# A change to a kernel

A Trainium2 kernel in raw Bass. Each change is traced through the code before it is run; then its result is given, and at the end why.

## The inputs

From the reference program:

~~~python
D_MODEL = 2048
BATCH = 1
SEQ = 256
DEPTH = 1
GRID_W = 64
CTX_LEN = 256
HEAD_DIM = 128
NA_HEADS = 8
RET_HEADS = 8
NA_WIDTH = NA_HEADS * HEAD_DIM
RET_WIDTH = RET_HEADS * HEAD_DIM
MIX_WIDTH = NA_WIDTH + RET_WIDTH
WIN_ROWS = 8
WIN_COLS = 16
RET_CHUNK = 128
ROPE_BASE = 10000.0
N_EXPERTS = 16
EXPERT_FF = 1024
CAPACITY_FACTOR = 2
N_MOD = 6
EPS = 1e-6
NEG_INF = -1e30
KV_COLS = 2 * NA_WIDTH + 2 * RET_WIDTH
IN_COLS = KV_COLS + NA_WIDTH + 2 * RET_WIDTH
LAT_SPLITS = (NA_WIDTH, 2 * NA_WIDTH, 2 * NA_WIDTH + RET_WIDTH, KV_COLS, KV_COLS + NA_WIDTH, KV_COLS + NA_WIDTH + RET_WIDTH)
CTX_KV_SPLITS = (NA_WIDTH, 2 * NA_WIDTH, 2 * NA_WIDTH + RET_WIDTH)
CTX_Q_SPLITS = (NA_WIDTH, NA_WIDTH + RET_WIDTH)
kernel_name = 'hybrid_natten_retention_ecmoe_dit_block'
_drawn_inputs = setup_inputs
def setup_inputs(seed: int = 0) -> dict:
    key = jax.random.key(seed)
    ks = jax.random.split(key, 24)
    f32 = jnp.float32
    def nrm(k, shape, scale):
        return jax.random.normal(k, shape, f32) * scale
    gamma0 = 1.0 - 2.0 ** (-5.0 - jnp.arange(RET_HEADS, dtype=f32))
    decay_logit = jnp.log(gamma0) - jnp.log1p(-gamma0)
    return {
        'x': nrm(ks[0], (BATCH, SEQ, D_MODEL), 1.0),
        'c': nrm(ks[1], (BATCH, D_MODEL), 1.0),
        'ctx': nrm(ks[2], (BATCH, CTX_LEN, D_MODEL), 1.0),
        'c_ctx': nrm(ks[3], (D_MODEL,), 1.0),
        'w_mod': nrm(ks[4], (DEPTH, D_MODEL, N_MOD * D_MODEL), 0.5 * D_MODEL ** -0.5),
        'b_mod': nrm(ks[5], (DEPTH, N_MOD * D_MODEL), 0.02),
        'norm_mix_w': 1.0 + nrm(ks[6], (DEPTH, D_MODEL), 0.02),
        'norm_ffn_w': 1.0 + nrm(ks[7], (DEPTH, D_MODEL), 0.02),
        'w_in': nrm(ks[8], (DEPTH, D_MODEL, IN_COLS), D_MODEL ** -0.5),
        'na_rpb': nrm(ks[9], (DEPTH, NA_HEADS, 2 * WIN_ROWS - 1, 2 * WIN_COLS - 1), 0.1),
        'ret_decay_fwd': decay_logit[None] + nrm(ks[10], (DEPTH, RET_HEADS), 0.1),
        'ret_decay_bwd': decay_logit[None] + nrm(ks[11], (DEPTH, RET_HEADS), 0.1),
        'ret_gn_w': 1.0 + nrm(ks[12], (DEPTH, RET_WIDTH), 0.02),
        'w_out': nrm(ks[13], (DEPTH, MIX_WIDTH, D_MODEL), MIX_WIDTH ** -0.5),
        'w_router': nrm(ks[14], (DEPTH, D_MODEL, N_EXPERTS), D_MODEL ** -0.5),
        'w_gate': nrm(ks[15], (DEPTH, N_EXPERTS, D_MODEL, EXPERT_FF), D_MODEL ** -0.5),
        'w_up': nrm(ks[16], (DEPTH, N_EXPERTS, D_MODEL, EXPERT_FF), D_MODEL ** -0.5),
        'w_down': nrm(ks[17], (DEPTH, N_EXPERTS, EXPERT_FF, D_MODEL), EXPERT_FF ** -0.5),
        'final_norm_w': 1.0 + nrm(ks[18], (D_MODEL,), 0.02),
    }
def setup_inputs(seed=0):
    import zlib
    import numpy as np
    out = dict(_drawn_inputs(seed))
    spreads = {}
    factors = {'b_mod': 3.121,
     'norm_mix_w': 8.0,
     'norm_ffn_w': 8.0,
     'na_rpb': 25.631,
     'ret_gn_w': 8.0,
     'final_norm_w': 8.061}
    for name, (base, spread) in spreads.items():
        noise = np.random.default_rng([zlib.crc32(name.encode()), seed]).standard_normal(out[name].shape)
        drawn = base * np.exp(spread * noise) if base else spread * noise
        out[name] = __import__('jax').numpy.asarray(drawn.astype(out[name].dtype))
    for name, factor in factors.items():
        out[name] = (out[name] * factor).astype(out[name].dtype)
    return out
~~~

## The kernel

This version passes the check below. Parts that the changes do not touch are left out, as marked.

~~~python
from contextlib import ExitStack
import concourse.bass as bass
import numpy as np
from concourse import mybir
F32 = mybir.dt.float32
F32R = mybir.dt.float32r
BF16 = mybir.dt.bfloat16
ALU = mybir.AluOpType
ACT = mybir.ActivationFunctionType
AX_X = mybir.AxisListType.X
P = 128
D = 2048
KC = D // P
SEQ = 256
# ... lines 15 to 23 left out
COL = {"kn": 0, "vn": 1024, "kr": 2048, "vr": 3072, "qn": 4096, "qr": 5120, "gr": 6144}
BLOCKS = [(kind, g) for fam in (("kn", "qn", "vn"), ("kr", "qr", "vr", "gr")) for g in range(2) for kind in fam]
NB = len(BLOCKS)
NO = D // 512
MOD_BEFORE = 8
PAIRED = 2
# ... lines 30 to 36 stand in the diff
MOD_SUMS[6, KC - 1] = ASIDE
MOD_FINISH = {((b, k + 1) if k + 1 < KC else (b + 1, 0)): i for (b, k), i in MOD_SUMS.items()}
# ... lines 39 to 44 stand in the diff
def ffn_dims(k):
    return slice(P * k, P * k + P)
def is_direct(b):
    return b < NB and BLOCKS[b][0] in ("kn", "qn")
def tiles_of(b):
    return 4 if b < NB and (BLOCKS[b][0][0] in "kv" or is_direct(b)) else 2
def place(b, k):
    return 2 * k + b if b < PAIRED else CHUNKS * b + k
def step_at(n):
    return (n % 2, n // 2) if n < CHUNKS * PAIRED else divmod(n, CHUNKS)
def bank_of(b, t):
    if b == 1:
        return 4 + t % 2
# ... lines 58 to 63 stand in the diff
    items = []
    for i in range(MOD_BEFORE):
        for q in range(4):
            items.append(("mod", i, q))
# ... lines 68 to 77 left out
def busy_until(item):
    kind, b, q = item
    if kind == "mod" and b < MOD_BEFORE:
        return 4 * b - (5 if q < 2 else 3)
    if kind == "mod":
        b, k = MOD_STEPS[KC * (b - MOD_BEFORE) + 2 * q + 1]
        return place(b, k)
    return place(b, 4 * q + 3) - AHEAD
def host_constants():
# ... lines 87 to 91 left out
    ident = np.eye(P)
# ... lines 93 to 105 left out
    small = np.concatenate([ident] + cos + sin + [slots, stack, sel], 1)
    spread = np.concatenate([np.tile(ident[:, 32 * e:32 * e + 32], (1, 4)) for e in range(4)], 1)
# ... lines 108 to 119 left out
def build(nc, x, x_cols, cond, w_mod_a, w_mod_b, b_row, w_in, rpb, w_out,
# ... lines 121 to 134 left out
    mh = at("mh", 64, [KC, SEQ], F32R)
    ml = at("ml", 80, [KC, SEQ], F32R)
# ... lines 137 to 145 left out
    mixT = at("mixT", 128, [KC, SEQ])
# ... lines 147 to 159 left out
    tmp = at("tmp", 172, [4, 512])
# ... lines 161 to 166 left out
    ropet = at("ropet", 184, [512])
# ... lines 168 to 201 left out
    ident = small[:, 0:128]
# ... lines 203 to 226 left out
    bank = [es.enter_context(nc.psum_tensor(f"bank{i}", [P, 512], F32)) for i in range(8)]
# ... lines 228 to 251 left out
    mod_small, mod_add, a_ready = sem("mod_small"), sem("mod_add"), sem("a_ready")
    lg_act, lg_dve = sem("lg_act"), sem("lg_dve")
    u_aff, uh_ok, ul_ok = sem("u_aff"), sem("uh_ok"), sem("ul_ok")
    hi_split, lo_split, chunk_used, tile_done = sem("hi_split"), sem("lo_split"), sem("chunk_used"), sem("tile_done")
    ev_act, ev_dve, roped = sem("ev_act"), sem("ev_dve"), sem("roped")
    kq_turned, kq_act, kq_dve = sem("kq_turned"), sem("kq_act"), sem("kq_dve")
    na_score, na_biased, na_exp, na_norm = sem("na_score"), sem("na_biased"), sem("na_exp"), sem("na_norm")
    na_turned, na_pt, na_out, na_mix = sem("na_turned"), sem("na_pt"), sem("na_out"), sem("na_mix")
# ... lines 260 to 263 left out
    ret_turned, ret_mix_a, ret_mix_d = sem("ret_turned"), sem("ret_mix_a"), sem("ret_mix_d")
    mh_ok, ml_ok = sem("mh_ok"), sem("ml_ok")
# ... lines 266 to 305 left out
    before = {}
# ... lines 307 to 311 left out
    def wait_projected(eng, b, t):
        if t == tiles_of(b) - 1 or b == 1:
            eng.wait_ge(chunk_used, place(b, KC - 1) + 1)
        else:
            eng.wait_ge(tile_done, n_tile[b] + t + 1)
    kq_blocks = [b for b in range(NB) if BLOCKS[b][0] in ("kr", "qr")]
    n_kq = {b: sum(tiles_of(i) for i in kq_blocks if i < b) for b in kq_blocks}
# ... lines 319 to 321 left out
    def wait_turned_read(eng, m):
        for b in kq_blocks:
            if n_kq[b] <= m < n_kq[b] + tiles_of(b):
                if BLOCKS[b][0][0] == "k":
                    eng.wait_ge(kq_dve, n_kk[b] + m - n_kq[b] + 1)
                else:
                    eng.wait_ge(kq_act, n_qq[b] + m - n_kq[b] + 1)
# ... lines 329 to 357 left out
    def _(sp):
        for j in range(4):
            sp.dma_start(xnT[:, 4 * j:4 * j + 4, :].rearrange("p k t -> p (k t)"), x_cols[j]).then_inc(tok_in[j], 16)
        for n, (kind, b, q) in enumerate(items):
            if fill[n] > 16:
# ... lines 363 to 365 left out
                elif k0 == "mod":
                    sp.wait_ge(mod_mac, KC * (b0 - MOD_BEFORE) + 2 * q0 + 2)
                else:
                    sp.wait_ge(lo_split, place(b0, 4 * q0 + 3) + 1)
            if kind == "mod" and b < MOD_BEFORE:
                src = w_mod_a[b, q]
            elif kind == "mod":
                src = w_mod_b[b - MOD_BEFORE, q]
            else:
                src = w_in[b, q] if b < NB else w_out[b - NB, q]
            sp.dma_start(slot_buf(slot[n]), src).then_inc(ring_full[slot[n]], 16)
        def expert_item(e, i, at_):
            d = moe_pairs[at_ % RING]
            src = (w_gate, w_up, w_down)[i // 4][bass.ds(e, 1), i % 4]
            sp.dma_start(pair_buf(d), src.rearrange("a p n -> (a p) n")).then_inc(ring_full[2 * d], 16)
# ... lines 381 to 383 left out
        sp.wait_ge(chunk_used, CHUNKS * NB)
# ... lines 385 to 388 left out
        for i in ring_items[:RING]:
# ... lines 390 to 394 left out
            if d == 4:
                sp.wait_ge(chunk_used, CHUNKS * (NB + NO))
# ... lines 397 to 429 left out
    def _(pe):
        mm = nc.tensor.matmul
        def mod_item(i, q):
            if i >= 2 and q == 0:
                pe.wait_ge(mod_add, i - 1)
            wait_item(pe, ("mod", i, q))
            w = slot_buf(slot[item_at["mod", i, q]]).rearrange("p (k c) -> p k c", k=4)
            for quad in range(4):
                last = mm(bank[6 + i % 2][32 * quad:32 * quad + 32, :], csT[:, 4 * q + quad, :],
                          w[:, quad, :], start=q == 0, stop=q == 3)
            last.then_inc(mod_item_used, 1)
        def mod_sums(i):
            if i < MOD_BEFORE:
                if i == 0:
                    pe.wait_ge(consts_in, 16)
                pe.wait_ge(part_act, i + 1)
                for j in range(4):
                    last = mm(bank[6 + i % 2][:, 2 * j:2 * j + 2], part[:, i % 2, P * j:P * j + P], sel, start=True, stop=True)
            else:
                pe.wait_ge(mod_mac, KC * (i - MOD_BEFORE + 1))
                pe.wait_ge(mod_add, i)
                acc = mod_acc(i)
                for half in range(2):
                    if (i - 4) // 2 in (2, 5):
                        quad = 2 * (i % 2) + half
                        last = mm(bank[7][32 * quad:32 * quad + 1, :], ones[:, 0:1], acc[:, 512 * half:512 * half + 512], start=True, stop=True)
                    else:
                        for i2 in range(4 * half, 4 * half + 4):
                            last = mm(bank[7][:, 2 * i2:2 * i2 + 2], acc[:, ffn_dims(i2)], ones[:, 0:2], start=True, stop=True)
            last.then_inc(mod_small, 1)
        def project(b, k, tiles=None):
            cidx = place(b, k)
            if b == 0:
                pe.wait_ge(ul_ok, k + 1)
            if b == NB:
                pe.wait_ge(ml_ok, k + 1)
            pe.wait_ge(lo_split, cidx + 1)
            wh, wl = whl[:, cidx % (AHEAD + 1), 0, :], whl[:, cidx % (AHEAD + 1), 1, :]
            hi, lo = (uh, ul) if b < NB else (mh, ml)
            for t in range(tiles_of(b)) if tiles is None else tiles:
                if k == 0 and before[b, t]:
                    wait_evacuated(pe, *before[b, t])
                ps = bank[bank_of(b, t)][:, :]
                cols = slice(P * t, P * t + P)
                if is_direct(b):
                    n = SEQ if BLOCKS[b][0] == "qn" else 2 * SEQ
                    to = ps[:, query_cols(b, t)] if BLOCKS[b][0] == "qn" else ps
                    shared = b == 1
                    mm(to, wh[:, cols], hi[:, k, 0:n], start=k == 0 and not (shared and t >= 2), stop=False)
                    mm(to, wl[:, cols], hi[:, k, 0:n], start=False, stop=False)
                    last = mm(to, wh[:, cols], lo[:, k, 0:n], start=False, stop=k == KC - 1 and not (shared and t < 2))
                else:
                    mm(ps, hi[:, k, cols], wh, start=k == 0, stop=False)
                    mm(ps, hi[:, k, cols], wl, start=False, stop=False)
                    last = mm(ps, lo[:, k, cols], wh, start=False, stop=k == KC - 1)
                if t == tiles_of(b) - 1:
# ... lines 486 to 501 stand in the diff
            if u == 0:
                wait_evacuated(pe, 3 * g + 1, 2)
                wait_evacuated(pe, 3 * g + 1, 3)
            if n >= 2:
                pe.wait_ge(na_biased, n - 1)
            hh, qt = u // 2, u % 2
            mm(bank[4 + u % 2][:, :], qT[:, hh, P * qt:P * qt + P], kT[:, hh, :], start=True, stop=True).then_inc(na_score, 1)
        def na_turn(g, u):
# ... lines 510 to 513 left out
            for kt in range(4):
                last = nc.tensor.transpose(bank[6][:, P * kt:P * kt + P], pb[:, u % 2, P * kt:P * kt + P], ident)
            last.then_inc(na_turned, 1)
        def na_values(g, u):
            hn = 4 * g + u // 2
            pe.wait_ge(na_pt, 8 * g + u + 1)
            if u == 1:
                wait_evacuated(pe, 3 * g + 2, 2)
                wait_evacuated(pe, 3 * g + 2, 3)
                pe.wait_ge(mod_add, sums_by(3 * g + 3, 8))
            if hn:
                pe.wait_ge(na_mix, hn)
# ... lines 526 to 529 left out
        def ret_scores(g, hh):
            n = 4 * g + hh
            if hh == 0:
# ... lines 533 to 536 left out
            for kt in range(4):
                last = mm(bank[4 + kt // 2][:, SEQ * (kt % 2):SEQ * (kt % 2) + SEQ], kT[:, hh, P * kt:P * kt + P],
                          qT[:, hh, :], start=True, stop=True)
            last.then_inc(ret_score, 1)
        def ret_values(g, hh):
            n = 4 * g + hh
            pe.wait_ge(ret_masked, n + 1)
            if hh == 0:
# ... lines 545 to 548 left out
            if hh == 1:
                pe.wait_ge(mod_add, sums_by(9 + 4 * g, 9))
            for it in range(2):
                for kt in range(4):
                    last = mm(bank[6 + hh % 2][:, P * it:P * it + P], pT[:, hh % 2, kt, P * it:P * it + P],
                              vv[:, kt, P * hh:P * hh + P], start=kt == 0, stop=kt == 3)
            last.then_inc(ret_out, 1)
        def ret_turn(g):
            pe.wait_ge(ret_gated, g + 1)
            pe.wait_ge(mod_add, sums_by(10 + 4 * g, 8))
            for hh in range(4):
                for it in range(2):
                    last = nc.tensor.transpose(bank[6 + hh // 2][:, SEQ * (hh % 2) + P * it:SEQ * (hh % 2) + P * it + P],
                                               pb[:, it, P * hh:P * hh + P], ident)
            last.then_inc(ret_turned, 1)
        def row_on_all(m, quad, dst):
            return mm(dst, ones[32 * quad:32 * quad + 1, :], mrow[32 * quad:32 * quad + 1, m, :], start=True, stop=True)
# ... lines 566 to 570 left out
        def pair(k):
            for b in range(PAIRED):
                project(b, k)
# ... lines 574 to 582 left out
        mod_item(0, 0)
        mod_item(0, 1)
        pe.wait_ge(diag_ok, 1)
        mm(bank[4][:, :], ones[:, :], diag, start=True, stop=True).then_inc(rstd_pe, 1)
        mod_item(0, 2)
        mod_item(0, 3)
        keep_clock(2)
        mod_sums(0)
        keep_clock(10)
        pair(0)
        for i in range(1, MOD_BEFORE):
            mod_item(i, 0)
            mod_item(i, 1)
            if i >= 2:
# ... lines 597 to 605 stand in the diff
            if cb:
                pe.wait_ge(ht_act, cb)
                pe.wait_ge(ht_dve, cb)
            for t in range(2):
                pe.wait_ge(h_ready, 2 * cb + (2 if cb == NO - 1 else t + 1))
                for i in range(4):
                    k = 4 * cb + i
                    bk = bank[(0 if cb == NO - 1 else 6) + i // 2]
                    last = nc.tensor.transpose(bk[:, SEQ * (i % 2) + P * t:SEQ * (i % 2) + P * t + P],
                                               h[:, t, ffn_dims(k)], ident)
            last.then_inc(h_turned, 1)
        def router_chunks(j):
            if j == 0:
                pe.wait_ge(row_act, 4)
                pe.wait_ge(a_ready, MOD_BEFORE + 1)
# ... lines 621 to 626 left out
        for b in range(PAIRED, NB + NO):
            for k in range(KC):
                if b < NB + NO - 1 or k < KC - LAST:
                    project(b, k)
                elif k == KC - LAST:
                    for t in range(2):
                        for kl in range(KC - LAST, KC):
                            project(b, kl, (t,))
                prev = b - 1
                if (b, k) in MOD_SUMS:
                    n_mixed = 4 * sum(1 for nb in NA_BLOCKS if nb < b or (nb, KC - 1) == (b, k))
                    if n_mixed:
                        pe.wait_ge(na_mix, n_mixed)
                    if (b, k) == (8, 6):
                        wait_turned_read(pe, n_kq[7] + 1)
                    mod_sums(MOD_SUMS[b, k])
                if prev in kq_blocks and 4 <= k < 4 + tiles_of(prev):
                    turn_tile(prev, k - 4)
# ... lines 645 to 652 left out
                if b in RET_BLOCKS:
                    g = RET_BLOCKS[b]
# ... lines 655 to 658 left out
                if prev in RET_BLOCKS and k == 8:
                    ret_turn(RET_BLOCKS[prev])
# ... lines 661 to 808 left out
    def _(act):
        a = nc.scalar.activation
        links = [0]
        def link(ins):
            links[0] += 1
            ins.then_inc(act_link, 1)
            act.wait_ge(act_link, links[0])
# ... lines 816 to 826 left out
        def decay_logs():
            act.wait_ge(lg_dve, 1)
            link(a(lg[:, 1, :], lg[:, 0, :], ACT.Exp, scale=-1.0))
            a(lg[:, 2, :], lg[:, 1, :], ACT.Ln, bias=1.0).then_inc(lg_act, 1)
        def mod_part(i):
# ... lines 832 to 834 left out
            a(part[:, i % 2, :], bank[6 + i % 2][:, :], ACT.Copy).then_inc(part_act, 1)
        def split(b, k):
# ... lines 837 to 839 left out
            if cidx > AHEAD:
                act.wait_ge(chunk_used, cidx - AHEAD)
            n = item_at["w", b, k // 4]
            a(whl[:, cidx % (AHEAD + 1), 0, :], slot_buf(slot[n])[:, 512 * (k % 4):512 * (k % 4) + 512], ACT.Copy).then_inc(hi_split, 1)
        def evacuate(b):
            kind = BLOCKS[b][0][0]
            for t in range(0, tiles_of(b), 2):
                wait_projected(act, b, t)
                if is_direct(b):
                    if b >= 3:
                        act.wait_ge(na_score, 8)
                    if kind == "k":
                        a(kT[:, t, :], bank[bank_of(b, t)][:, :], ACT.Copy).then_inc(ev_act, 1)
                    else:
# ... lines 854 to 864 stand in the diff
                    if kind == "g" and BLOCKS[b][1]:
                        act.wait_ge(ret_gated, 1)
                    if kind == "v" and b == 5:
                        act.wait_ge(na_out, 4)
# ... lines 869 to 872 left out
                a(dst, bank[bank_of(b, t)][:, :], ACT.Copy).then_inc(ev_act, 1)
        def query_tile(b, t):
            act.wait_ge(kq_turned, n_kq[b] + t + 1)
            src = bank[6 + (n_kq[b] + t) % 2][:, :].rearrange("p (h n) -> p h n", h=4)
            a(qT[:, :, P * t:P * t + P], src, ACT.Copy, scale=SCALE).then_inc(kq_act, 1)
# ... lines 878 to 882 left out
        def na_keep(g, u):
            act.wait_ge(na_turned, 8 * g + u + 1)
            src = bank[6][:, :].rearrange("p (k n) -> p k n", k=4)
            a(pT[:, (u // 2) % 2, :, P * (u % 2):P * (u % 2) + P], src, ACT.Copy).then_inc(na_pt, 1)
        def na_mixed(g, u):
            hn = 4 * g + u // 2
            act.wait_ge(na_out, hn + 1)
            a(mixT[:, hn, :], bank[7][:, 0:SEQ], ACT.Copy).then_inc(na_mix, 1)
# ... lines 891 to 899 left out
        def ret_keep(g, hh):
            n = 4 * g + hh
            act.wait_ge(ret_out, n + 1)
            if hh == 0 and g:
                act.wait_ge(ret_turned, 1)
            src = bank[6 + hh % 2][:, 0:SEQ].rearrange("p (t e) -> p t e", t=2)
            a(pb[:, :, P * hh:P * hh + P], src, ACT.Copy).then_inc(ret_kept, 1)
        def ret_mixed(g, half):
            act.wait_ge(ret_turned, g + 1)
            hn = 8 + 4 * g + 2 * half
            a(mixT[:, hn, :], bank[6 + half][:, 0:SEQ], ACT.Copy, scale=gnc[:, hn - 8:hn - 7]).then_inc(ret_mix_a, 1)
        def ahead(cidx):
            b, k = step_at(cidx)
            split(b, k)
            if b == 0:
                if k % 2 == 0:
                    act.wait_ge(a_ready, k // 2 + 1)
                act.wait_ge(normed, k + 1)
                link(a(xnT[:, k, SEQ:512], xnT[:, k, SEQ:512], ACT.Identity, scale=acol[:, 1, k:k + 1],
# ... lines 919 to 935 stand in the diff
                act.wait_ge(ml_ok, KC)
            a(hTT[:, 4 * cb:4 * cb + 2, :], bank[0 if cb == NO - 1 else 6][:, :].rearrange("p (k n) -> p k n", k=2),
              ACT.Copy).then_inc(ht_act, 1)
        mod_part(0)
        ahead(0)
        for i in range(1, MOD_BEFORE):
            for n in range(4 * i - 3, 4 * i):
                ahead(n)
            mod_part(i)
            ahead(4 * i)
        ahead(CHUNKS * PAIRED - 3)
        ahead(CHUNKS * PAIRED - 2)
        for m in range(2):
            act.dma_start(mrow[0:P:32, m, :], b_row[m]).then_inc(rows_in, 16)
        ahead(CHUNKS * PAIRED - 1)
        ahead(CHUNKS * PAIRED)
        evacuate(0)
        ahead(CHUNKS * PAIRED + 1)
        for b in range(PAIRED, NB + NO):
            prev = b - 1
# ... lines 956 to 964 stand in the diff
                    decay_logs()
                if b == 2 and k == 1:
                    act.dma_start(bias[:, :, :, :].rearrange("p h s c -> p (h s c)"),
                                  rpb.rearrange("p h s c -> p (h s c)")).then_inc(bias_in, 16)
                if b == 3 and k == 1:
                    act.dma_start(decay[:, :], k_decay).then_inc(decay_in, 16)
                if prev in kq_blocks and BLOCKS[prev][0][0] == "q" and 4 <= k < 6:
                    query_tile(prev, k - 4)
# ... lines 973 to 979 left out
                        na_mixed(g, k - 7)
                if b + 1 in RET_BLOCKS and k == 12:
                    gamma_powers(4 * RET_BLOCKS[b + 1])
                if b in RET_BLOCKS:
# ... lines 984 to 990 stand in the diff
                    act.wait_ge(ev_act, n_even[prev] + 1)
                    a(gg[:, :, :], gg[:, :, :], ACT.Silu).then_inc(gate_act, 1)
                if b == NB and k == 2:
                    act.wait_ge(chunk_used, CHUNKS * NB)
# ... lines 995 to 1003 left out
                if b >= NB and k == 9:
# ... lines 1005 to 1008 left out
                    a(part[:, cb % 2, :], bank[4 + cb % 2][:, :], ACT.Copy).then_inc(row_act, 1)
                if b > NB and k == 5:
                    keep_stream(b - NB - 1)
                if b > NB and k in (3, 4):
                    cb, t = b - 1 - NB, k - 3
                    act.wait_ge(h_ready, 2 * cb + t + 1)
                    a(tmp[:, t, :], h[:, t, 512 * cb:512 * cb + 512], ACT.Square,
                      accum_out=ss[:, 4 * t + cb:4 * t + cb + 1]).then_inc(h_sq, 1)
        for t in range(2):
            act.wait_ge(h_ready, 2 * NO - 1 + t)
            a(tmp[:, t, :], h[:, t, 1536:2048], ACT.Square, accum_out=ss[:, 4 * t + 3:4 * t + 4]).then_inc(h_sq, 1)
# ... lines 1020 to 1023 left out
        act.wait_ge(chunk_used, CHUNKS * (NB + NO))
        for cb in range(4):
            act.wait_ge(row_bc, NO + cb + 1)
            a(m5[:, 512 * cb:512 * cb + 512], bank[6 + cb % 2][:, :], ACT.Copy).then_inc(row_act, 1)
        with act.Fori(0, 4) as g:
            act.wait_ge(og_pe, g + 1)
            a(tg[:, :], bank[5][:, SEQ:2 * SEQ], ACT.Copy).then_inc(tg_ok, 1)
            for ei in range(4):
                for m in range(2):
# ... lines 1033 to 1035 left out
                    a(gup[:, 2 * m, :], bank[2 * m][:, :], ACT.Copy).then_inc(gu_act, 1)
# ... lines 1037 to 1039 left out
        for i in range(8):
            cb, t = i // 2, i % 2
            act.wait_ge(comb_add, E * 8 - 8 + i + 2)
            a(tmp[:, t, :], h[:, t, 512 * cb:512 * cb + 512], ACT.Square,
# ... lines 1044 to 1048 left out
        a(h2n[:, 0, 0:1024], h2n[:, 0, 0:1024], ACT.Copy, scale=rs[:, 0:1]).then_inc(f_out_a, 1)
    @block.vector
    def _(dve):
        v = nc.vector
        links = [0]
        def link(ins):
            links[0] += 1
            ins.then_inc(dve_link, 1)
            dve.wait_ge(dve_link, links[0])
        for j in range(4):
            dve.wait_ge(squares, j + 1)
            link(v.tensor_tensor(sq[:, j, 0:1024], sq[:, j, 0:1024], sq[:, j, 1024:2048], ALU.add))
            v.tensor_tensor(stat[:, j, :], sq[:, j, 0:512], sq[:, j, 512:1024], ALU.add).then_inc(folded, 1)
        dve.wait_ge(token_sq, 4)
        v.tensor_scalar(rs[:, 4:8], bank[5][:, 0:4], 1.0 / D, EPS, ALU.mult, ALU.add).then_inc(mean_sq, 1)
# ... lines 1064 to 1073 left out
        def decay_logs(last):
            if last:
                dve.wait_ge(lg_act, 1)
                link(v.tensor_scalar(lg[:, 0, :], decs, 0.0, None, ALU.min))
                v.tensor_tensor(lg[:, 3, :], lg[:, 0, :], lg[:, 2, :], ALU.subtract).then_inc(lg_dve, 1)
# ... lines 1079 to 1081 left out
        def mod_finish(i):
            dve.wait_ge(mod_small, i + 1)
            m = (i - 4) // 2
            if i < MOD_BEFORE:
                for mi in range(2):
                    last = v.tensor_tensor(modc[:, mi, 2 * i:2 * i + 2, :],
                                           bank[6 + i % 2][:, 4 * mi:4 * mi + 4].rearrange("p (k c) -> p k c", c=2),
                                           bcol[:, mi, 2 * i:2 * i + 2].unsqueeze(2).broadcast_to([P, 2, 2]), ALU.add)
                last.then_inc(mod_add, 1)
            elif m in (2, 5):
                if i == MOD_BEFORE:
                    dve.wait_ge(rows_in, 32)
                for half in range(2):
                    r = 32 * (2 * (i % 2) + half)
                    last = v.tensor_tensor(mrow[r:r + 1, m // 3, :], mrow[r:r + 1, m // 3, :], bank[7][r:r + 1, :], ALU.add)
                last.then_inc(mod_add, 1)
            else:
                mi = m - 1
                k0 = 8 * (i % 2)
                v.tensor_tensor(modc[:, mi, k0:k0 + 8, :], bank[7][:, 0:16].rearrange("p (k c) -> p k c", c=2),
                                bcol[:, mi, k0:k0 + 8].unsqueeze(2).broadcast_to([P, 8, 2]), ALU.add).then_inc(mod_add, 1)
        def mod_multiply(i, k):
# ... lines 1104 to 1112 left out
            else:
                dve.wait_ge(mod_mac, KC * (i - MOD_BEFORE) + k)
                ins = v.scalar_tensor_tensor(out=acc, in0=w, scalar=csT[:, k, 0:1], in1=acc, op0=ALU.mult, op1=ALU.add)
            ins.then_inc(mod_mac, 1)
        def norm_scale(i):
            dve.wait_ge(mod_add, i + 1)
            ks = slice(2 * i, 2 * i + 2)
            for c in range(2):
                last = v.scalar_tensor_tensor(out=acol[:, c, ks], in0=modc[:, 1, ks, c], scalar=1.0,
                                              in1=nmc[:, ks], op0=ALU.add, op1=ALU.mult)
            last.then_inc(a_ready, 1)
            dve.wait_ge(a_ready, i + 1)
        def split(b, k):
# ... lines 1126 to 1128 left out
            v.tensor_tensor(whl[:, cidx % (AHEAD + 1), 1, :], slot_buf(slot[n])[:, 512 * (k % 4):512 * (k % 4) + 512],
                            whl[:, cidx % (AHEAD + 1), 0, :].bitcast(F32), ALU.subtract).then_inc(lo_split, 1)
        def evacuate(b):
            kind = BLOCKS[b][0][0]
            for t in range(1, tiles_of(b), 2):
                wait_projected(dve, b, t)
                if is_direct(b):
                    if b >= 3:
                        dve.wait_ge(na_score, 8)
                    if kind == "k":
                        v.tensor_copy(kT[:, t, :], bank[bank_of(b, t)][:, :]).then_inc(ev_dve, 1)
                    else:
# ... lines 1141 to 1150 stand in the diff
                    if kind == "v" and b == 5:
                        dve.wait_ge(na_out, 4)
                    if kind == "v" and b == 8:
                        dve.wait_ge(na_out, 8)
# ... lines 1155 to 1163 stand in the diff
            hn, qt = 4 * g + u // 2, u % 2
            if n == 0:
                dve.wait_ge(bias_in, 16)
            dve.wait_ge(na_score, n + 1)
# ... lines 1168 to 1170 left out
            v.tensor_tensor(pb[:, u % 2, 0:SEQ], bank[4 + u % 2][:, 0:SEQ],
                            bias[:, hn, s:s + 4, :].rearrange("p a b -> p (a b)"), ALU.add)
            link(v.tensor_copy(pb[:, u % 2, SEQ:512], bank[4 + u % 2][:, SEQ:512]))
            link(v.tensor_reduce(prec[:, n % 4:n % 4 + 1], pb[:, u % 2, :], AX_X, ALU.max))
            v.tensor_scalar(nmax[:, n % 4:n % 4 + 1], prec[:, n % 4:n % 4 + 1], -1.0, None, ALU.mult).then_inc(na_biased, 1)
        def na_normal(g, u):
            n = 8 * g + u
            dve.wait_ge(na_exp, n + 1)
            link(v.reciprocal(prec[:, n % 4:n % 4 + 1], psumm[:, n % 4:n % 4 + 1]))
            v.tensor_scalar(pb[:, u % 2, :], pb[:, u % 2, :], prec[:, n % 4:n % 4 + 1], None, ALU.mult).then_inc(na_norm, 1)
        def ret_mask(g, hh):
            n = 4 * g + hh
# ... lines 1183 to 1186 left out
            for kt in range(4):
                o = P * (1 - kt % 2)
                last = v.tensor_tensor(pT[:, hh % 2, kt, :], bank[4 + kt // 2][:, SEQ * (kt % 2):SEQ * (kt % 2) + SEQ],
                                       wmask[:, hh % 2, kt // 2, o:o + SEQ], ALU.mult)
            last.then_inc(ret_masked, 1)
        def head_moments(g, hh):
            dve.wait_ge(ret_kept, 4 * g + hh + 1)
            for it in range(2):
                last = v.bn_stats(bst[:, 2 * hh + it, :], pb[:, it, P * hh:P * hh + P])
            last.then_inc(ret_stats, 1)
        def ret_moments(g):
# ... lines 1198 to 1201 left out
            link(last)
            v.tensor_scalar(rg[:, :], mv[:, :, 1], EPS, None, ALU.add).then_inc(ret_var, 1)
        def ret_normal(g):
            dve.wait_ge(ret_rstd, g + 1)
            for hh in range(4):
                for it in range(2):
                    i = 2 * hh + it
                    last = v.tensor_scalar(pb[:, it, P * hh:P * hh + P], pb[:, it, P * hh:P * hh + P], mv[:, i, 0:1],
                                           rg[:, i:i + 1], ALU.subtract, ALU.mult)
            link(last)
# ... lines 1212 to 1214 left out
        def ret_mixed(g, half):
            dve.wait_ge(ret_turned, g + 1)
            dve.wait_ge(ret_mix_a, 2 * g + half + 1)
            hn = 9 + 4 * g + 2 * half
            v.tensor_scalar(mixT[:, hn, :], bank[6 + half][:, SEQ:512], gnc[:, hn - 8:hn - 7], None, ALU.mult).then_inc(ret_mix_d, 1)
        def router_weights():
            link(v.scalar_tensor_tensor(out=a2[:, :], in0=modc[:, 3, :, 0], scalar=1.0, in1=nfc[:, :], op0=ALU.add, op1=ALU.mult))
            link(v.tensor_tensor(wrb, wr[:, :, :], modc[:, 2, :, 0:1].broadcast_to([P, KC, E]), ALU.mult))
            v.tensor_reduce(shift_sum, wrb.rearrange("p k e -> p e k"), AX_X, ALU.add).then_inc(shift_in, 1)
            dve.wait_ge(masks, 8)
            link(v.memset(wr_pad[:, :, :], 0.0))
            link(v.tensor_tensor(wr_pad[:, :, 0:E], wr[:, :, :], a2[:, :].unsqueeze(2).broadcast_to([P, KC, E]), ALU.mult))
# ... lines 1227 to 1229 left out
        def keep_stream(cb):
            dve.wait_ge(h_turned, cb + 1)
            src = bank[1 if cb == NO - 1 else 7][:, :].rearrange("p (k n) -> p k n", k=2)
            v.tensor_copy(hTT[:, 4 * cb + 2:4 * cb + 4, :], src).then_inc(ht_dve, 1)
        def residual(cb):
# ... lines 1235 to 1238 left out
            for t in range(2):
                wait_projected(dve, b, t)
                link(v.tensor_tensor(tmp[:, 2 + t, :], bank[bank_of(b, t)][:, :], part[:, cb % 2, :], ALU.mult))
                v.tensor_tensor(h[:, t, 512 * cb:512 * cb + 512], h[:, t, 512 * cb:512 * cb + 512], tmp[:, 2 + t, :],
                                ALU.add).then_inc(h_ready, 1)
        def ahead(cidx):
            b, k = step_at(cidx)
            if b == 0:
                dve.wait_ge(normed, k + 1)
                v.tensor_scalar(xnT[:, k, 0:SEQ], xnT[:, k, 0:SEQ], acol[:, 0, k:k + 1], modc[:, 0, k, 0:1],
                                ALU.mult, ALU.add).then_inc(u_aff, 1)
            split(b, k)
# ... lines 1251 to 1260 stand in the diff
        norm_scale(0)
        ahead(0)
        normalize(2)
        normalize(3)
        for i in range(1, MOD_BEFORE):
            for n in range(4 * i - 3, 4 * i):
                ahead(n)
            if 2 * i + 2 < KC:
                normalize(2 * i + 2)
                normalize(2 * i + 3)
            mod_finish(i)
            norm_scale(i)
            ahead(4 * i)
        ahead(CHUNKS * PAIRED - 3)
        ahead(CHUNKS * PAIRED - 2)
        ahead(CHUNKS * PAIRED - 1)
        ahead(CHUNKS * PAIRED)
        evacuate(0)
        ahead(CHUNKS * PAIRED + 1)
        for b in range(PAIRED, NB + NO):
            prev = b - 1
            for k in range(KC):
                if k == 0 and 0 <= prev < NB:
                    evacuate(prev)
                if prev in RET_BLOCKS and k == 9:
                    ret_mixed(RET_BLOCKS[prev], 0)
                    ret_mixed(RET_BLOCKS[prev], 1)
                if b in NA_BLOCKS:
                    g = NA_BLOCKS[b]
                    if 4 <= k < 12:
                        na_bias(g, k - 4)
                    if 5 <= k < 13:
# ... lines 1293 to 1298 stand in the diff
                    router_weights()
                if b > NB and k == 5:
                    keep_stream(b - NB - 1)
                if (b, k) in MOD_FINISH:
# ... lines 1303 to 1307 left out
                if prev in kq_blocks and BLOCKS[prev][0][0] == "k" and 4 <= k < 8:
                    key_tile(prev, k - 4)
                if b in RET_BLOCKS:
                    g = RET_BLOCKS[b]
# ... lines 1312 to 1315 left out
                if prev in RET_BLOCKS and k == 3:
                    ret_moments(RET_BLOCKS[prev])
                if prev in RET_BLOCKS and k == 5:
                    ret_normal(RET_BLOCKS[prev])
                if prev in RET_BLOCKS and k == 7:
                    ret_gate(RET_BLOCKS[prev])
        residual(NO - 1)
        dve.wait_ge(h_sq, 2 * NO)
        link(v.tensor_reduce(rs[:, 2:4], ss[:, :].rearrange("p (t c) -> p t c", t=2), AX_X, ALU.add))
        v.tensor_scalar(rs[:, 4:6], rs[:, 2:4], 1.0 / D, EPS, ALU.mult, ALU.add).then_inc(mean_sq, 1)
# ... lines 1326 to 1332 left out
        for t in range(2):
            last = v.scalar_tensor_tensor(out=aff[:, t, :], in0=bank[5][:, E * t:E * t + E], scalar=rs[:, t:t + 1],
                                          in1=shift_lg, op0=ALU.mult, op1=ALU.add)
        link(last)
        link(v.tensor_reduce(rmax, aff[:, :, :], AX_X, ALU.max))
        v.tensor_tensor(aff[:, :, :], aff[:, :, :], rmax.unsqueeze(2).broadcast_to([P, 2, E]),
                        ALU.subtract).then_inc(r_dve, 1)
        dve.wait_ge(r_act, 1)
        link(v.tensor_reduce(rsum, aff[:, :, :], AX_X, ALU.add))
        link(v.reciprocal(rmax, rsum))
        v.tensor_tensor(aff[:, :, :], aff[:, :, :], rmax.unsqueeze(2).broadcast_to([P, 2, E]), ALU.mult).then_inc(r_dve, 1)
        dve.wait_ge(r_pe, 2)
        link(v.tensor_copy(affT[0:E, 0, :], bank[0][0:E, 0:SEQ]))
        for i in range(4):
            left = affT[0:E, 3 if i else 0, :]
            link(v.max(top8[0:E, 8 * i:8 * i + 8], left))
            if i < 3:
                link(v.match_replace(affT[0:E, 3, :], top8[0:E, 8 * i:8 * i + 8], left, -1.0))
# ... lines 1351 to 1386 left out
        def scattered(g, ei, cb, into_acc=False):
            for t in range(2):
# ... lines 1389 to 1391 left out
                v.tensor_tensor(hs, hs, ps[:, :], ALU.add).then_inc(comb_add, 1)
# ... lines 1393 to 1409 left out
        def tokens_of(g):
            for j in range(8):
                dve.wait_ge(gathered, g * 8 + (j + 1))
                for k in (2 * j, 2 * j + 1):
                    last = v.tensor_scalar(xg[:, k, :], bank[2 + j % 2][:, P * (k % 2):P * (k % 2) + P], a2[:, k:k + 1],
                                           modc[:, 2, k, 0:1], ALU.mult, ALU.add)
# ... lines 1416 to 1440 left out
        for t in range(2):
            last = v.tensor_tensor(h[:, t, :], h[:, t, :], acc[:, t, :], ALU.add)
        link(last)
# ... lines 1444 to 1448 left out
        for t in range(2):
            link(v.tensor_tensor(h2n[:, t, 1536:2048], h[:, t, 1536:2048], fwb[:, 1536:2048], ALU.mult))
        dve.wait_ge(f_sq_a, 8)
        link(v.tensor_reduce(rs[:, 2:4], ss[:, :].rearrange("p (t c) -> p t c", t=2), AX_X, ALU.add))
        v.tensor_scalar(rs[:, 4:6], rs[:, 2:4], 1.0 / D, EPS, ALU.mult, ALU.add).then_inc(f_mean, 1)
# ... lines 1454 to 1459 left out
    def _(pool):
        gp = nc.gpsimd
        links = [0]
        def link(ins):
            links[0] += 1
            ins.then_inc(pool_link, 1)
            pool.wait_ge(pool_link, links[0])
        gp.memset(csT[:, :, :], 0.0).then_inc(pool_init, 1)
        gp.memset(ones[:, :], 1.0).then_inc(pool_init, 1)
        gp.memset(mhalf[:, :], -0.5).then_inc(pool_init, 1)
        pool.wait_ge(pool_init, 3)
        pool.wait_ge(mean_sq, 1)
        gp.tensor_tensor(rs[:, 0:4], rs[:, 4:8], mhalf[:, 0:4], ALU.pow).then_inc(rstd_ok, 1)
        def rope(b, t):
# ... lines 1474 to 1490 stand in the diff
                pool.wait_ge(masks, n)
            if n >= 2:
                pool.wait_ge(ret_masked, n - 1)
            if n == 0:
                pool.wait_ge(na_biased, 16)
                pool.wait_ge(decay_in, 16)
            link(gp.tensor_tensor(wmask[:, n % 2, 1, :], gfb[:, 0, 256:640], gfb[:, 1, 0:384], ALU.add))
            gp.tensor_tensor(gfb[:, 0, 0:384], gfb[:, 0, 0:384], decay[:, 1280:1664], ALU.mult)
            link(gp.tensor_tensor(gfb[:, 1, 256:640], gfb[:, 1, 256:640], decay[:, 1664:2048], ALU.mult))
            gp.tensor_tensor(wmask[:, n % 2, 0, :], gfb[:, 0, 0:384], gfb[:, 1, 256:640], ALU.add).then_inc(masks, 1)
        for b in range(NB):
            if b in kq_blocks and BLOCKS[b][0][1] == "r":
                rope(b, 0)
                rope(b, 1)
            if b + 1 in RET_BLOCKS:
                mask(4 * RET_BLOCKS[b + 1])
            if b in RET_BLOCKS:
                for hh in range(1, 4):
                    mask(4 * RET_BLOCKS[b] + hh)
                pool.wait_ge(ret_var, RET_BLOCKS[b] + 1)
                gp.tensor_tensor(rg[:, :], rg[:, :], mhalf[:, :], ALU.pow).then_inc(ret_rstd, 1)
        pool.wait_ge(mean_sq, 2)
        gp.tensor_tensor(rs[:, 0:2], rs[:, 4:6], mhalf[:, 0:2], ALU.pow).then_inc(rstd_ok, 1)
        pool.wait_ge(moe_used, EARLY + 1)
        gp.memset(acc[:, :, :], 0.0).then_inc(acc_zero, 1)
        pool.wait_ge(fw_in, 16)
        pool.wait_ge(gathered, 32)
        for i in range(6):
# ... lines 1519 to 1521 left out
            gp.tensor_tensor(h2n[:, t, cs], h[:, t, cs], fwb[:, cs], ALU.mult).then_inc(f_pre, 1)
        pool.wait_ge(f_mean, 1)
        gp.tensor_tensor(rs[:, 0:2], rs[:, 4:6], mhalf[:, 0:2], ALU.pow).then_inc(f_rstd, 1)
# ... lines 1525 to 1575 left out
~~~

## The check

Each version is built for the chip and then run in the instruction-level simulator with its race detector on. The run must end, and the outputs must be finite and agree with the reference within bounds. A version can fail by a data race, a semaphore race, a deadlock, NaN or inf, wrong values, a read of memory that it has not written, or a refusal by the build. The simulator fills memory that was never written with NaN and refuses most reads of bytes that still belong to an earlier tile.

## Change 1, to the kernel above

~~~diff
--- before.py
+++ after.py
@@ -30,7 +30,7 @@
 MOD_STEPS = [(b, k) for b in (2, 3) for k in range(KC)] + [(4, k) for k in range(4, KC, 2)] + \
             [(b, k) for b in (5, 6) for k in range(KC)] + [(7, k) for k in range(8, KC, 2)] + \
             [(8, k) for k in range(KC)] + [(10, k) for k in range(KC)] + [(11, k) for k in range(8, KC, 2)] + \
-            [(12, k) for k in range(KC)] + [(13, 1), (13, 3)]
+            [(12, k) for k in range(KC - 1)] + [(13, 1), (13, 3), (13, 5)]
 MOD_AT = {step: (MOD_BEFORE + n // KC, n % KC) for n, step in enumerate(MOD_STEPS)}
 ASIDE = 11
 MOD_SUMS = {((b, k + 1) if k + 1 < KC else (b + 1, 0)): i for (b, k), (i, c) in MOD_AT.items() if c == KC - 1 and i != ASIDE}
@@ -39,6 +39,7 @@
 AHEAD = 2
 LAST = AHEAD + 1
 CHUNKS = KC
+MIX_FROM = 11
 SPLIT, SPARE, EARLY = 3, 7, 9
 NA_BLOCKS = {3: 0, 6: 1}
 RET_BLOCKS = {9: 0, 13: 1}
@@ -58,6 +59,10 @@
     return t + (2 if b >= NB and (b - NB) % 2 == 0 else 0)
 def query_cols(b, t):
     return slice(SEQ * (t // 2), SEQ * (t // 2) + SEQ) if b == 1 else slice(0, SEQ)
+def turn_order(b):
+    return (2, 3, 0, 1) if BLOCKS[b][0] == "kr" else (0, 1)
+def stage_of(b, t):
+    return (t + 2) % 4 if b == 6 else t
 def sums_by(b, k):
     return MOD_BEFORE + sum(1 for step in MOD_SUMS if step <= (b, k))
 def stream_items():
@@ -486,16 +491,16 @@
                     last.then_inc(chunk_used, 1)
                 elif k == KC - 1:
                     last.then_inc(tile_done, 1)
-        def turn_tile(b, t):
-            m = n_kq[b] + t
+        def turn_tile(b, i):
+            m, t = n_kq[b] + i, turn_order(b)[i]
             wait_evacuated(pe, b, t)
             if BLOCKS[b][0][1] == "r" and t < 2:
                 pe.wait_ge(roped, n_rope[b] + t + 1)
             if m >= 2:
                 wait_turned_read(pe, m - 2)
-            pe.wait_ge(mod_add, sums_by(b + 1, 4 + t))
+            pe.wait_ge(mod_add, sums_by(b + 1, 4 + i))
             for hh in range(4):
-                last = nc.tensor.transpose(bank[6 + m % 2][:, P * hh:P * hh + P], tmp[:, t, P * hh:P * hh + P], ident)
+                last = nc.tensor.transpose(bank[6 + m % 2][:, P * hh:P * hh + P], tmp[:, stage_of(b, t), P * hh:P * hh + P], ident)
             last.then_inc(kq_turned, 1)
         def na_scores(g, u):
             n = 8 * g + u
@@ -597,9 +602,9 @@
                 pair(2 * i - 2)
             mod_item(i, 2)
             mod_item(i, 3)
+            project(1, 2 * i - 1)
+            mod_sums(i)
             project(0, 2 * i - 1)
-            mod_sums(i)
-            project(1, 2 * i - 1)
         for k in range(KC - 2, KC):
             pair(k)
         def turn_stream(cb):
@@ -854,11 +859,10 @@
                         a(qT[:, t, :], bank[bank_of(b, t)][:, query_cols(b, t)], ACT.Copy, scale=SCALE).then_inc(ev_act, 1)
                     continue
                 if kind in "kq":
-                    dst = tmp[:, t, :]
-                    i = kq_blocks.index(b)
-                    if i:
+                    dst = tmp[:, stage_of(b, t), :]
+                    if kq_blocks.index(b):
                         act.wait_ge(kq_turned, n_kq[b])
-                    else:
+                    elif stage_of(b, t) < 2:
                         act.wait_ge(mod_small, ASIDE + 1)
                 else:
                     dst = (vv if kind == "v" else gg)[:, t, :]
@@ -919,17 +923,19 @@
                        bias=modc[:, 0, k, 1:2]))
                 act.wait_ge(u_aff, k + 1)
                 a(uh[:, k, :], xnT[:, k, :], ACT.Copy).then_inc(uh_ok, 1)
-            if b == NB:
-                if k == 0:
-                    act.wait_ge(na_mix, 8)
-                if k == 8:
-                    act.wait_ge(ret_mix_a, 2)
-                    act.wait_ge(ret_mix_d, 2)
-                if k == 12:
-                    act.wait_ge(ret_mix_a, 4)
-                    act.wait_ge(ret_mix_d, 4)
-                act.wait_ge(chunk_used, CHUNKS * (NB - 1) + k // 2 + 1)
-                a(mh[:, k, :], mixT[:, k, :], ACT.Copy).then_inc(mh_ok, 1)
+            if b == NB and k >= KC - MIX_FROM:
+                mix_upper(k)
+        def mix_upper(k):
+            if k == 0:
+                act.wait_ge(na_mix, 8)
+            if k == 8:
+                act.wait_ge(ret_mix_a, 2)
+                act.wait_ge(ret_mix_d, 2)
+            if k == 12:
+                act.wait_ge(ret_mix_a, 4)
+                act.wait_ge(ret_mix_d, 4)
+            act.wait_ge(chunk_used, CHUNKS * (NB - 1) + k // 2 + 1)
+            a(mh[:, k, :], mixT[:, k, :], ACT.Copy).then_inc(mh_ok, 1)
         def keep_stream(cb):
             act.wait_ge(h_turned, cb + 1)
             if cb == 0:
@@ -956,9 +962,13 @@
             for k in range(KC):
                 if k == 0 and 0 <= prev < NB:
                     evacuate(prev)
+                    if prev in RET_BLOCKS:
+                        ret_keep(RET_BLOCKS[prev], 3)
                 if prev in RET_BLOCKS and k == 9:
                     ret_mixed(RET_BLOCKS[prev], 0)
                     ret_mixed(RET_BLOCKS[prev], 1)
+                if b == NB - 1 and k >= MIX_FROM:
+                    mix_upper(k - MIX_FROM)
                 if CHUNKS * b + k + AHEAD < CHUNKS * (NB + NO):
                     ahead(CHUNKS * b + k + AHEAD)
                 if b == 2 and k == 6:
@@ -984,7 +994,7 @@
                     g = RET_BLOCKS[b]
                     if k in (2, 5, 8):
                         gamma_powers(4 * g + 1 + (k - 2) // 3)
-                    if k in (6, 9, 12, 15):
+                    if k in (6, 9, 12):
                         ret_keep(g, (k - 6) // 3)
                 if prev in RET_BLOCKS and k == 2:
                     act.wait_ge(ev_dve, n_even[prev] + 1)
@@ -1141,10 +1151,10 @@
                         v.tensor_scalar(qT[:, t, :], bank[bank_of(b, t)][:, query_cols(b, t)], SCALE, None, ALU.mult).then_inc(ev_dve, 1)
                     continue
                 if kind in "kq":
-                    dst = tmp[:, t, :]
+                    dst = tmp[:, stage_of(b, t), :]
                     if kq_blocks.index(b):
                         dve.wait_ge(kq_turned, n_kq[b])
-                    else:
+                    elif stage_of(b, t) < 2:
                         dve.wait_ge(mod_small, ASIDE + 1)
                 else:
                     dst = (vv if kind == "v" else gg)[:, t, :]
@@ -1155,9 +1165,10 @@
                     if kind == "v" and b == 12:
                         dve.wait_ge(ret_out, 4)
                 v.tensor_copy(dst, bank[bank_of(b, t)][:, :]).then_inc(ev_dve, 1)
-        def key_tile(b, t):
-            dve.wait_ge(kq_turned, n_kq[b] + t + 1)
-            src = bank[6 + (n_kq[b] + t) % 2][:, :].rearrange("p (h n) -> p h n", h=4)
+        def key_tile(b, i):
+            t = turn_order(b)[i]
+            dve.wait_ge(kq_turned, n_kq[b] + i + 1)
+            src = bank[6 + (n_kq[b] + i) % 2][:, :].rearrange("p (h n) -> p h n", h=4)
             v.tensor_copy(kT[:, :, P * t:P * t + P], src).then_inc(kq_dve, 1)
         def na_bias(g, u):
             n = 8 * g + u
@@ -1251,10 +1262,12 @@
             if b == 0:
                 dve.wait_ge(uh_ok, k + 1)
                 v.tensor_tensor(ul[:, k, :], xnT[:, k, :], uh[:, k, :].bitcast(F32), ALU.subtract).then_inc(ul_ok, 1)
-            if b == NB:
-                dve.wait_ge(mh_ok, k + 1)
-                dve.wait_ge(chunk_used, CHUNKS * (NB - 1) + KC // 2 + k // 2 + 1)
-                v.tensor_tensor(ml[:, k, :], mixT[:, k, :], mh[:, k, :].bitcast(F32), ALU.subtract).then_inc(ml_ok, 1)
+            if b == NB and k >= KC - MIX_FROM:
+                mix_lower(k)
+        def mix_lower(k):
+            dve.wait_ge(mh_ok, k + 1)
+            dve.wait_ge(chunk_used, CHUNKS * (NB - 1) + KC // 2 + k // 2 + 1)
+            v.tensor_tensor(ml[:, k, :], mixT[:, k, :], mh[:, k, :].bitcast(F32), ALU.subtract).then_inc(ml_ok, 1)
         normalize(0)
         normalize(1)
         mod_finish(0)
@@ -1293,6 +1306,8 @@
                         na_normal(g, k - 5)
                 if CHUNKS * b + k + AHEAD < CHUNKS * (NB + NO):
                     ahead(CHUNKS * b + k + AHEAD)
+                if b == NB - 1 and k >= MIX_FROM:
+                    mix_lower(k - MIX_FROM)
                 if k == 2 and prev >= NB:
                     residual(prev - NB)
                 if b == NB + 1 and k == 8:
@@ -1474,17 +1489,18 @@
             wait_evacuated(pool, b, t)
             if n_rope[b] + t:
                 pool.wait_ge(roped, n_rope[b] + t)
-            tv = tmp[:, t, :].rearrange("p (h a f e) -> p h a f e", h=4, a=2, f=2)
+            s = stage_of(b, t)
+            tv = tmp[:, s, :].rearrange("p (h a f e) -> p h a f e", h=4, a=2, f=2)
             rv = ropet[:, :].rearrange("p (h a f e) -> p h a f e", h=4, a=2, f=2)
             sv = sinT[:, t, :].rearrange("p (a f e) -> p a f e", a=2, f=2)
             for f in range(2):
                 swapped = gp.tensor_tensor(rv[:, :, :, f], tv[:, :, :, 1 - f],
                                            sv[:, :, f].unsqueeze(1).broadcast_to([P, 4, 2, 32]), ALU.mult)
             link(swapped)
-            link(gp.tensor_tensor(tmp[:, t, :].rearrange("p (h d) -> p h d", h=4),
-                                  tmp[:, t, :].rearrange("p (h d) -> p h d", h=4),
+            link(gp.tensor_tensor(tmp[:, s, :].rearrange("p (h d) -> p h d", h=4),
+                                  tmp[:, s, :].rearrange("p (h d) -> p h d", h=4),
                                   cosT[:, t, :].unsqueeze(1).broadcast_to([P, 4, P]), ALU.mult))
-            gp.tensor_tensor(tmp[:, t, :], tmp[:, t, :], ropet[:, :], ALU.add).then_inc(roped, 1)
+            gp.tensor_tensor(tmp[:, s, :], tmp[:, s, :], ropet[:, :], ALU.add).then_inc(roped, 1)
         def mask(n):
             pool.wait_ge(powers, 2 * n + 2)
             if n:
~~~

### Trace

1. The diff, hunk by hunk.
- `MOD_STEPS`: (12,15) becomes (13,5), which touches `mod_mac`, `MOD_SUMS`, `MOD_FINISH` and bank 7.
- `MIX_FROM = 11` is new.
- `turn_order` and `stage_of` are new and reorder the `tmp` slots and the turned tiles.
- `turn_tile` now goes by i, touching banks 6/7, `tmp` and `kq_turned`.
- The PE prologue swaps `project(0, 2 * i - 1)` and `project(1, 2 * i - 1)` around `mod_sums(i)`, touching `whl`, `chunk_used`, `uh`/`ul` and banks 0 to 7.
- ACT and DVE `evacuate` use `stage_of`, and the `mod_small` wait applies only to stages below 2.
- `mix_upper`/`mix_lower` move chunks 0..4 into block 13, touching `mh`, `ml`, `mh_ok` and `ml_ok`.
- `ret_keep` hh=3 moves after `evacuate(prev)` at k=0 of the next block.
- `key_tile` and `rope` follow the new order and staging.

2. `MOD_STEPS`. The old list is 32+6+32+4+16+16+4+16+2 = 128. The new list ends 15+3 and is again 128. Item 15 is n=112..127, ending at (13,5), so its sum is at (13,6) and its finish at (13,7). `ret_values(1,1)` waits `mod_add` for `sums_by(13, 9)`, which counts (13,6), so bank 7 keeps its guard. The exact k of that call is left out, but `ret_keep(g, 1)` at k=9 puts it near 8, after (13,6). This hunk holds as far as the printed lines show.

3. Mix chunks. In block 13, k=11..15 gives chunks 0..4, and `k >= KC - MIX_FROM` gives 5..15 in `ahead`. That is sixteen in all, in order. `mh` sits at 64 with 1 KiB per chunk. Chunk 0 waits `chunk_used` 13*16+1 and chunk 4 waits 13*16+3. `mix_lower(0)` waits 13*16+9 and `mix_lower(4)` waits 13*16+11. DVE at (13,11) has already issued the split for (13,13), so PE can reach (13,8). `na_mix` 8 is waited before chunk 0, and DVE reads `mixT` behind `mh_ok`. No cycle appears.

4. Staging of block 6. Here `stage_of` maps t=0,1,2,3 to slots 2,3,0,1. `ASIDE` is item 11, summed at (6,15). ACT t=2 (slot 0) and DVE t=3 (slot 1) still wait `mod_small` 12. Slots 2 and 3 lose that wait. Whether item 11's accumulator lies only in slots 0 and 1 depends on `mod_acc`, whose lines are left out, though its 1024 floats equal exactly two slots. `rope(6, 0)` works on slot 2 and `turn_tile(6, 2)` reads t=0 from slot 2 after `roped`. These agree.

5. Turn order. For b=6: i=0 takes t=2, m=0, bank 6; i=3 takes t=1, m=3, bank 7. `key_tile` uses the same i for bank and count and t for the `kT` columns. Block 7 evacuates after `kq_turned` 4, when all four slots have been read. Block 10 behaves alike with stage = t. Consistent.

6. Does `project(1, k)` before `project(0, k)` read `uh`/`ul` unguarded? The wait `pe.wait_ge(ul_ok, k + 1)` is only for `b == 0`. `project(1, k)` waits `lo_split` at 2k+2. DVE raises that in `ahead(2k+1)`, issued after the `ul[:, k]` subtraction of `ahead(2k)`. The Trainium skill calls VectorE's queue strict FIFO, and that subtraction itself waited `uh_ok`. This thinner guard leans on that order alone and is not the main concern.

7. Does the swap keep the meaning of `chunk_used`? `place(0, k)` is 2k and `place(1, k)` is 2k+1. `split` writes `whl[:, cidx % (AHEAD + 1)]`, three buffers, after `act.wait_ge(chunk_used, cidx - AHEAD)`. Chunk c overwrites chunk c-3, and waiting for c-2 means "chunks 0..c-3 are used", provided PE consumes them in index order.

First trip, i=1. `pair(0)` leaves `chunk_used` at 2. PE now runs `project(1, 1)`, cidx 3, buffer 0, and `chunk_used` becomes 3. Then comes `mod_sums(1)`, then `project(0, 1)`, cidx 2, buffer 2. ACT's chunk 5 goes to buffer 5 % 3 = 2 and waits `chunk_used` 3. That is met while `project(0, 1)` has not yet read buffer 2.

8. Does something else hold ACT back? ACT runs `mod_part(1)`, `ahead(4)`, then `ahead(5)` in the next trip. `ahead(4)` waits `chunk_used` 2, then `a_ready` 2. `a_ready` 2 comes from `norm_scale(1)` after `mod_add` 2, which comes from `mod_small` 2, raised by PE's `mod_sums(1)`. That is before `project(0, 1)` in PE's order. The remaining waits of `ahead(4)` on other engines are `normed` and `u_aff`, from DVE; none is raised by `project(0, 1)`. `ahead(5)` then has `chunk_used` 3 plus the left-out lines of `split`, whose place suggests the ring wait. DVE's low half, `whl[..., 1, :]`, follows ACT's split; its printed part adds no wait on PE.

So ACT's write of chunk 5 into buffer 2 and the twelve matmuls of `project(0, 1)` that read `wh`/`wl` from buffer 2 are unordered. Before the change, PE used cidx 2 first, and `chunk_used` 3 meant exactly that.

9. Middle trip, i=4. k=7, cidx 14 and 15. `chunk_used` reaches 15 with chunk 14 unread. Chunk 17 waits 15 and writes buffer 17 % 3 = 2 = 14 % 3. Last trip, i=7: cidx 26 and 27, and chunk 29 waits 27 and writes buffer 2 = 26 % 3. All seven trips have the hole.

10. Could the swap hang instead? `project(1, 1)` needs `lo_split` 4. Chunk 3's split waits `chunk_used` 1, already met. Chunk 4 waits 2, also met. The waits advance, so no deadlock comes before the race.

11. `ret_keep(g, 3)` after `evacuate(prev)`: PE's `ret_turn` is at k=8, and DVE's `ret_moments` is at k=3 of the next block. ACT reaches `ret_keep` before its `gate_act` work at k=2. `evacuate` for block 9 or 13 waits on projection and, for g=1, `ret_gated` 1, raised long before. No cycle is visible.

12. Weighing. The strongest finding is in the prologue: `chunk_used` counts completions out of index order, so the split of chunk 4i+1 may overwrite `whl` while `project(0, 2i-1)` still has to read it. Stale or mixed weights could give wrong values, but the race detector should meet the unordered pair first, already at i=1. The hidden lines of `split` would have to contain a stricter PE wait to save it, and the printed wait makes that unlikely. The forecast is a data race on `whl`.

Verdict before the run: it fails with a data race (chance of passing: 4 in 100).

### Result

The version failed with a data race.

~~~text
RaceCondition: Single-core race (core 0)
WRITE(whl_73) without proper synchronization with prior op READ(whl_73) which is PE instruction #142, but this WRITE is only synchronized with PE instructions through #139.
Prior Instruction I-780 :  PE Matmult out=[dt.float32@bank0_set:[[512, 128], [1, 512]]] in=[dt.float32r@ul_66_set+512:[[8192, 128], [1, 512]], dt.float32r@whl_73_set+2048:[[3072, 128], [1, 128]]] start_tensor_calc=False stop_tensor_calc=False tile_size=(128, 128) tile_position=(0, 0) 
Current Instruction I-6674 : ACT Activation wait:S[chunk_used]>=3 out=[dt.float32r@whl_73_set+2048:[[3072, 128], [1, 512]]] in=[dt.float32@ring_49_set+11264:[[16384, 128], [1, 512]], 0, 1, 0] func=ActivationFunctionType.Copy  update:S[hi_split]++1
~~~

## Trying a fix

Step 7 found this: `chunk_used` >= 3 is met by `project(1, 1)`, while `whl_73` at offset 2048 is buffer 2, still read by PE #142 in `project(0, 1)`. Restoring index order in the prologue cures every trip; `mod_sums(i)` stays between the projections.

~~~diff
--- before.py
+++ after.py
@@ -603,7 +603,7 @@
             mod_item(i, 2)
             mod_item(i, 3)
+            project(0, 2 * i - 1)
+            mod_sums(i)
             project(1, 2 * i - 1)
-            mod_sums(i)
-            project(0, 2 * i - 1)
         for k in range(KC - 2, KC):
             pair(k)
~~~

With index order back, `chunk_used` 3 again follows the last read of chunk 2, and `project(0, k)` takes the `ul_ok` wait first. No count changes. The remaining risk is a later fault hidden by this early one: slots 2 and 3 of `tmp` without the `mod_small` wait, the earlier `mix_upper` chunks, or the moved `ret_keep`. Their printed counts agree, but `mod_acc` and some call places are left out, so passing is likely rather than sure. Chance of passing: 85 in 100.

The patched version passed the check.

The run confirms that the prologue race is gone and no later fault shows in the simulator; the patched version was not run on a chip. The patch cures the fault. It gives up the whole prologue hunk, which is back to its lines before the change; the other hunks stay, but no run tested one of them alone. The forecast says itself that `mod_acc` and some call places are left out.

## Why change 1 failed

The rule comes from the code. `split` keeps three buffers, and `act.wait_ge(chunk_used, cidx - AHEAD)` counts finished chunks without naming them. It frees chunk c-3 only if PE finishes chunks in index order. Before the change, `project(0, 2 * i - 1)` ahead of `project(1, 2 * i - 1)` gave that order.

A chip could be harmed: the Trainium skill's overview says unsynchronised engines sharing memory are a real hazard.

The trace in hindsight. The trace's forecast was right. Step 7 decided it, and step 8 showed that ACT's other waits reach back only to `mod_sums(1)`, as the message's limit bears out.

Steps 2, 4, 8 and 12 rested in part on left-out lines. The message settles the doubt of steps 8 and 12: the left-out lines of `split` hold no wait on PE strict enough to order this write.

Step 6's thinner guard on `uh`/`ul` is gone from the patched version, where `project(0, k)` again comes first with its `ul_ok` wait. For the hunks of steps 2 to 5 and 11, the pass shows only that the check reported nothing.

To carry over. When a change reorders a consumer whose single counter frees ring buffers, recompute which indices the count has covered at each reuse; the count by itself protects a buffer only if it cannot be reached before that buffer's last read is done. Here, that takes index order.
